# A change to a kernel

A Trainium2 kernel in raw Bass. Each change is traced through the code before it is run; then its result is given, and at the end why.

## The inputs

From the reference program:

~~~python
D_MODEL = 1024
BATCH = 1
SEQ = 256
DEPTH = 1
CHUNK = 64
N_MEM = 256
EPS = 1e-6
ROPE_THETA = 10000.0
RET_HEADS = 4
RET_DK = 64
RET_DV = 128
SWA_HEADS = 4
SWA_KV_HEADS = 2
SWA_DH = 64
SWA_WINDOW = 128
SWA_WIN_CHUNKS = SWA_WINDOW // CHUNK
MEM_HEADS = 4
MEM_DH = 64
N_EXPERTS = 32
TOP_K = 4
D_EXPERT = D_MODEL
SWIGLU_LIMIT = 7.0
SWIGLU_ALPHA = 1.702
MOE_BLOCK = 256
RET_QK_W = RET_HEADS * RET_DK
RET_V_W = RET_HEADS * RET_DV
SWA_Q_W = SWA_HEADS * SWA_DH
SWA_KV_W = SWA_KV_HEADS * SWA_DH
MEM_Q_W = MEM_HEADS * MEM_DH
MEM_KV_W = 2 * MEM_HEADS * MEM_DH
MIX_WIDTH = RET_V_W + SWA_Q_W + MEM_Q_W
IN_SPLITS = (RET_QK_W, RET_QK_W, RET_V_W, RET_V_W, SWA_Q_W, SWA_KV_W, SWA_KV_W, MEM_Q_W)
IN_WIDTH = RET_QK_W * 2 + RET_V_W * 2 + SWA_Q_W + SWA_KV_W * 2 + MEM_Q_W
kernel_name = "hybrid_retention_swa_memory_moe_block"
_drawn_inputs = setup_inputs
def setup_inputs(seed: int = 0) -> dict:
    key = jax.random.key(seed)
    ks = jax.random.split(key, 24)
    f32 = jnp.float32
    nrm = lambda k, shape, s: jax.random.normal(k, shape, f32) * s
    gain = lambda k, shape: 1.0 + 0.02 * jax.random.normal(k, shape, f32)
    x = jax.random.normal(ks[0], (BATCH, SEQ, D_MODEL), f32)
    mem = jax.random.normal(ks[1], (BATCH, N_MEM, D_MODEL), f32)
    offsets = jax.random.randint(ks[2], (BATCH, 1), 0, 64, dtype=jnp.int32) * CHUNK
    positions = (offsets + jnp.arange(SEQ, dtype=jnp.int32)[None, :]).astype(jnp.int32)
    return {
        "x": x,
        "mem": mem,
        "positions": positions,
        "g_mix": gain(ks[3], (DEPTH, D_MODEL)),
        "g_mem": gain(ks[4], (DEPTH, D_MODEL)),
        "w_in": nrm(ks[5], (DEPTH, D_MODEL, IN_WIDTH), D_MODEL ** -0.5),
        "w_mem_kv": nrm(ks[6], (DEPTH, D_MODEL, MEM_KV_W), D_MODEL ** -0.5),
        "swa_q_gain": gain(ks[7], (DEPTH, SWA_DH)),
        "swa_k_gain": gain(ks[8], (DEPTH, SWA_DH)),
        "swa_sinks": nrm(ks[9], (DEPTH, SWA_HEADS), 0.5),
        "mem_q_gain": gain(ks[10], (DEPTH, MEM_DH)),
        "mem_k_gain": gain(ks[11], (DEPTH, MEM_DH)),
        "w_out": nrm(ks[12], (DEPTH, MIX_WIDTH, D_MODEL), MIX_WIDTH ** -0.5),
        "g_ffn": gain(ks[13], (DEPTH, D_MODEL)),
        "w_router": nrm(ks[14], (DEPTH, D_MODEL, N_EXPERTS), D_MODEL ** -0.5),
        "b_router": nrm(ks[15], (DEPTH, N_EXPERTS), 0.01),
        "w_up": nrm(ks[16], (DEPTH, N_EXPERTS, D_MODEL, 2 * D_EXPERT), D_MODEL ** -0.5),
        "b_up": nrm(ks[17], (DEPTH, N_EXPERTS, 2 * D_EXPERT), 0.01),
        "w_down": nrm(ks[18], (DEPTH, N_EXPERTS, D_EXPERT, D_MODEL), D_EXPERT ** -0.5),
        "b_down": nrm(ks[19], (DEPTH, N_EXPERTS, D_MODEL), 0.01),
    }
def setup_inputs(seed=0):
    import zlib
    import numpy as np
    out = dict(_drawn_inputs(seed))
    spreads = {}
    factors = {'g_mem': 7.977,
     'swa_q_gain': 19.191,
     'swa_k_gain': 27.685,
     'swa_sinks': 8.0,
     'mem_q_gain': 6.196,
     'mem_k_gain': 5.577,
     'b_up': 36.727,
     'b_down': 42.49,
     'g_ffn': 4.505,
     'b_router': 7.242}
    for name, (base, spread) in spreads.items():
        noise = np.random.default_rng([zlib.crc32(name.encode()), seed]).standard_normal(out[name].shape)
        drawn = base * np.exp(spread * noise) if base else spread * noise
        out[name] = __import__('jax').numpy.asarray(drawn.astype(out[name].dtype))
    for name, factor in factors.items():
        out[name] = (out[name] * factor).astype(out[name].dtype)
    return out
~~~

## The kernel

This version passes the check below. Parts that the changes do not touch are left out, as marked.

~~~python
from contextlib import ExitStack
import numpy as np
import concourse.bass as bass
from concourse import mybir
P = 128
CHUNK = 64
EPS = 1e-6
ROPE_THETA = 10000.0
RET_HEADS, RET_DV = 4, 128
SWA_HEADS, SWA_KV_HEADS = 4, 2
MEM_HEADS = 4
DH = 64
TOP_K = 4
LIMIT = 7.0
ALPHA = 1.702
SCALE = DH ** -0.5
MASKED = -1e30
FAR = 1e9
GONE = 3.0e38
SLOTS = 64
RING = 12
SLOT_COLS = 4096
# ... lines 23 to 25 left out
ALU = mybir.AluOpType
ACT = mybir.ActivationFunctionType
AX_X = mybir.AxisListType.X
TWO_PI_HI = 6.28125
TWO_PI_MID = float(np.float32(np.round((2 * np.pi - TWO_PI_HI) * 2.0 ** 20) / 2.0 ** 20))
TWO_PI_LO = float(np.float32(2 * np.pi - TWO_PI_HI - TWO_PI_MID))
ROUND = 12582912.0
PI = float(np.float32(np.pi)) - 2.0 ** -22
CONST_WIDTHS = {"ident": P, "iota": SLOTS, "half": 2, "row": 18, "before": P, "inv": DH // 2, "band": 6, "dist": 3 * P}
CONST_AT = {}
CONST_COLS = 0
# ... lines 37 to 39 left out
KEPT_CONSTS, EARLY_CONSTS, NARROW_CONSTS = CONST_AT["row"][1], CONST_AT["before"][1], CONST_AT["band"][1]
ROW_WIDTHS = {"swa_q": DH, "swa_k": DH, "mem_q": DH, "mem_k": DH, "sinks": SWA_HEADS, "b_router": 32}
ROW_AT = {}
ROW_COLS = 0
# ... lines 44 to 46 left out
GAIN_ROWS = ROW_AT["sinks"][0]
def shape_constants(n_experts):
    c = np.zeros((P, CONST_COLS), np.float32)
    def put(name, a):
        lo, hi = CONST_AT[name]
        c[:a.shape[0], lo:hi] = a
# ... lines 53 to 72 left out
def layer_kernel(nc, x, mem, x_turned, mem_turned, positions, w_mq, w_in, w_mem_kv, small_params, w_out_rows, w_router, w_moe, b_up,
                 b_down, constants, out):
    _, S, D = x.shape
    E = w_router.shape[2]
    F = b_up.shape[2] // 2
    TILES = S // P
    KD = D // P
    KF = F // P
    PAIRS = E // 2
    BLOCKS = S // SLOTS
    N = 512
    MQ_BANKS = RV_BANKS = RET_O_BANKS = (2, 7)
    MIXED_BANKS = (0, 1, 3, 4)
    HEAD_BANKS = (5, 6, 0, 1)
    RET_BANKS = (2, 7, 3, 4)
    H2_BANKS, H2_LAST = (2, 7, 5, 6), 3
    ROUTE_BANKS, COUNT_BANKS = (2, 5), (2, 4)
    FIRST_GATHER_BANKS, GATHER_BANKS = (1, 3, 4, 4), (3, 1)
    DOWN_BANKS, TURN_BANKS, BACK_BANK = (0, 2), (0, 1), 2
    RESULT_BANKS = (4, 5, 6, 7)
    assert (S, D, F, E) == (256, 1024, 1024, P // 4) and mem.shape[1] == S
    MIX_CHUNKS = 8
    UP_CHUNKS = KD
    DOWN_CHUNKS = KF // 2
    PAIR_CHUNKS = UP_CHUNKS + DOWN_CHUNKS
    TWOS = PAIR_CHUNKS // 2
    assert RING == PAIR_CHUNKS
    FIRST_ORDER = (0, 1, 4, 5, 2, 3, 6, 7, 8, 9, 10, 11)
    SECOND_PIECES = {0: (3, 4), **{j: (0, 4, 8) for j in range(1, 6)}, 9: (3, 8)}
    THIRD_PIECES = (0, 3, 4, 8)
    LATE_SLOT = 10
    MOVED, MOVED_SLOT, MOVED_BANKS = 3 * 512, 9, (6, 7, 5)
    LATE_PIECES = ((2048, 4096), (0, 1024), (1024, 2048))
    TWO_LOADS = [int(sum(1 + (len(LATE_PIECES) - 1 if j == LATE_SLOT else j == LATE_SLOT + 1) + (len(SECOND_PIECES[j]) - 1 if j in SECOND_PIECES else 1)
                         for j in (2 * d, 2 * d + 1))) + (d in (0, MOVED_SLOT // 2)) for d in range(TWOS)]
    BDOWN_PAIR = 8
    WIDE = (4, 12)
    FIRST_PIECES = (0, 1, 2, 4, KD)
    GAIN_COLS = 3 * KD
    FILLING = 8
    with ExitStack() as ctx:
        def sb(name, shape, dt=F32):
            return ctx.enter_context(nc.sbuf_tensor(name, shape, dt))
        def sem(name):
            return ctx.enter_context(nc.semaphore(name))
        psum = ctx.enter_context(nc.psum_tensor("psum", [P, 8, N], F32))
# ... lines 119 to 121 left out
        at = [RING * SLOT_COLS]
        def carve(cols):
            at[0] += cols
            assert at[0] < everything.shape[1]
            return everything[:, at[0] - cols:at[0]]
        def tiles(a, t=TILES):
            return a.rearrange("p (t n) -> p t n", t=t)
        def taken(slot, *widths):
            at, parts = slot * SLOT_COLS, []
            for n in widths:
                parts.append(everything[:, at:at + n])
                at += n
            assert at <= (slot + 1) * SLOT_COLS
            return parts
        norm_gain = carve(GAIN_COLS)
        xy = carve(TILES * D).rearrange("p (t d) -> p t d", t=TILES)
# ... lines 138 to 144 left out
        rs_ffn = carve(TILES)
        sel_and_gated = carve(2 * TILES * P)
        sel, gated = (tiles(a) for a in (sel_and_gated[:, 0:TILES * P], sel_and_gated[:, TILES * P:]))
# ... lines 148 to 150 left out
        XT_cols, early_half, sig = carve(KD * P), carve(KF * P + D), carve(N)
        actT_cols, Y = early_half[:, 0:KF * P], early_half[:, KF * P:]
        XT, actT = (a.rearrange("p (k s) -> p k s", k=KD) for a in (XT_cols, actT_cols))
        glu, lin = Y[:, 0:N], Y[:, N:2 * N]
        def borrowed(buffer, *widths):
            at, parts = 0, []
            for n in widths:
                parts.append(buffer[:, at:at + n])
                at += n
            assert at <= buffer.shape[1]
            return parts
        angle, cos2, sin2, cosr, sinr, pos_f = borrowed(XT_cols, 4 * TILES * (DH // 2), *[TILES * DH] * 4, TILES)
        angle = angle.rearrange("p (a t n) -> p a t n", a=4, t=TILES)
        cos2, sin2, cosr, sinr = (tiles(a) for a in (cos2, sin2, cosr, sinr))
        pos_i = pos_f.bitcast(I32)
        wr, = borrowed(back_cols, KD * E)
        gain_rows, = borrowed(actT_cols, GAIN_ROWS)
        router, narrow_const, late_rows = borrowed(sig, TILES * E * 5 + SLOTS, NARROW_CONSTS - EARLY_CONSTS, ROW_COLS - GAIN_ROWS)
        wr = wr.rearrange("p (k e) -> p k e", k=KD)
        logits, chosen, spared, powers, spots = (tiles(router[:, i * TILES * E:(i + 1) * TILES * E]) for i in range(5))
        iota_one = router[:, TILES * E * 5:]
        ones, before = borrowed(sel_and_gated[:, TILES * P:], P, P)
        small, = borrowed(gatesT_cols, 256)
        dist, = borrowed(Y, CONST_COLS - NARROW_CONSTS)
        swa_gain, = borrowed(sig, 6 * DH)
        swa_gain = swa_gain.rearrange("p (h d) -> p h d", h=6)
        w_mq_sb, mem_sb = taken(0, KD * 256, TILES * D)
        w_mq_sb = w_mq_sb.rearrange("p (k n) -> p k n", k=KD)
        mem_sb = mem_sb.rearrange("p (t d) -> p t d", t=TILES)
        w_group = [everything[:, n * SLOT_COLS:(n + 1) * SLOT_COLS] for n in (1, 2, 3, 9)]
# ... lines 181 to 208 left out
        used = [0]
        def cols(n):
            used[0] += n
            assert used[0] <= small.shape[1]
            return small[:, used[0] - n:used[0]]
# ... lines 214 to 218 left out
        ss_ret, rs_ret = cols(8), cols(8)
        ss_half = cols(5)
        mem_max, mem_neg, mem_sum, mem_inv = cols(8), cols(8), cols(8), cols(8)
        swa_max, swa_neg, swa_sum, swa_sink, swa_inv = cols(8), cols(8), cols(8), cols(8), cols(8)
        minus_half = cols(16)
        posf = cols(TILES)
        top_v = cols(32).rearrange("p (t j) -> p t j", t=TILES)
        top_neg, top_sum, top_inv = cols(TILES), cols(TILES), cols(TILES)
        top_g = cols(8).rearrange("p (t j) -> p t j", t=TILES)
        count_f = cols(1)
        def constant(name):
            lo, hi = CONST_AT[name]
            return const[:, lo:hi] if hi <= KEPT_CONSTS else narrow_const[:, lo - EARLY_CONSTS:hi - EARLY_CONSTS]
        def parameter(name):
            lo, hi = ROW_AT[name]
            return gain_rows[:, lo:hi] if hi <= GAIN_ROWS else late_rows[:, lo - GAIN_ROWS:hi - GAIN_ROWS]
        ident = constant("ident")
        ones_ready = sem("ones_ready")
        const_in, x_in, mem_in = (
# ... lines 238 to 252 left out
        dve_step, pool_step = sem("dve_step"), sem("pool_step")
# ... lines 254 to 275 left out
        RET_READ, MEM_READ, SWA_READ = TILES, TILES + 1, TILES + 2
        cat_mem, cat_swa, ret_gated, ret_turned, cat_ret = (
            sem("cat_mem"), sem("cat_swa"), sem("ret_gated"), sem("ret_turned"), sem("cat_ret"))
        x2_half, h2_half, h2T_half, xt_first = sem("x2_half"), sem("h2_half"), sem("h2T_half"), sem("xt_first")
        mixed, x2_ready = sem("mixed"), sem("x2_ready")
        h2_turned, h2T_ready, routed, top_ready, top_exp = (
            sem("h2_turned"), sem("h2T_ready"), sem("routed"), sem("top_ready"), sem("top_exp"))
        chosen_ready, gates_ready, placed, count_ready = (
            sem("chosen_ready"), sem("gates_ready"), sem("placed"), sem("count_ready"))
        gates_turned, counted = sem("gates_turned"), sem("counted")
        sel_first = sem("sel_first")
        sel_ready, gated_ready, whose_ready = sem("sel_ready"), sem("gated_ready"), sem("whose_ready")
        biased, gathered, xt_ready = sem("biased"), sem("gathered"), sem("xt_ready")
        gathered_two = sem("gathered_two")
        moved = sem("moved")
        glu_ready, lin1_ready = sem("glu_ready"), sem("lin1_ready")
        sig_ready, act_ready = sem("sig_ready"), sem("act_ready")
        up_done = sem("up_done")
        up_read = sem("up_read")
        gatesT_ready, bdown_used = sem("gatesT_ready"), sem("bdown_used")
        gated_turned, back_ready = sem("gated_turned"), sem("back_ready")
        act_turned, actT_ready = sem("act_turned"), sem("actT_ready")
        y_half = sem("y_half")
        down_half, y_ready, combined, y_added = sem("down_half"), sem("y_ready"), sem("combined"), sem("y_added")
        def pair_used(q):
            return q * PAIR_CHUNKS + (MIX_CHUNKS + PAIR_CHUNKS)
        def last_half_in(n, i):
            if n == 0:
                return ((two_in[4],), (odd_in[4],), (two_in[5],), (quarters_in[0],))[i]
            return ((tenth_half_in,), (quarters_in[1],), (quarters_in[2],), (quarters_in[3], last_quarter_in))[i]
        block = ctx.enter_context(nc.Block())
        def overflowing(eng):
            eng.wait_ge(count_ready, 1)
            return eng.value_load(count_i[0:1, 0:1], min_val=0, max_val=S) > SLOTS
        def further_blocks(eng, pair):
            with eng.Fori(0, BLOCKS - 1) as b:
                with eng.Fori(0, PAIRS) as p:
                    pair(b * PAIRS + p, p)
        def x_piece(i):
            return slice((KD - FIRST_PIECES[i + 1]) * S, (KD - FIRST_PIECES[i]) * S + (0 if i else GAIN_COLS))
        @block.sync
        def _(sp):
# ... lines 318 to 322 left out
            for t in range(TILES):
                sp.dma_start(xy[:, t], x[0, t * P:(t + 1) * P, :]).then_inc(x_in[t], 16)
            sp.dma_start(pos_i, positions).then_inc(const_in, 16)
            sp.dma_start(gain_rows, small_params[:, 0:GAIN_ROWS]).then_inc(params_in, 16)
            sp.dma_start(late_rows, small_params[:, GAIN_ROWS:]).then_inc(params_in, 16)
            sp.dma_start(slots[0][:, 0:2048], w_mq).then_inc(w_mq_in, 16)
            sp.dma_start(memT_cols, mem_turned.rearrange("p k n -> p (k n)")).then_inc(memT_in, 16)
# ... lines 330 to 332 left out
            sp.dma_start(const, constants[:, 0:KEPT_CONSTS]).then_inc(const_in, 16)
            sp.dma_start(before, constants[:, KEPT_CONSTS:EARLY_CONSTS]).then_inc(const_in, 16)
            sp.dma_start(narrow_const, constants[:, EARLY_CONSTS:NARROW_CONSTS]).then_inc(const_in, 16)
            sp.dma_start(dist, constants[:, NARROW_CONSTS:]).then_inc(const_in, 16)
            for n in range(3):
                sp.dma_start(w_group[n], w_in[n]).then_inc(w_group_in[n], 16)
            sp.dma_start(wr, w_router[0].rearrange("(k p) e -> p k e", p=P)).then_inc(router_in, 16)
            def two_chunks(idx):
                return w_moe[bass.ds(idx, 1)].rearrange("o r c -> (o r) c")
            def two_of_pair(p, d):
                return two_chunks(p * (TWOS // 2) + d // 2)[:, d % 2 * 2 * SLOT_COLS:(d % 2 + 1) * 2 * SLOT_COLS]
            def chunk(n):
                return w_moe[n // 4, :, n % 4 * SLOT_COLS:(n % 4 + 1) * SLOT_COLS]
            def first_chunk(j):
                sp.dma_start(slots[j], chunk(j)).then_inc(two_in[j // 2], 16)
# ... lines 348 to 376 left out
            for half in range(2):
# ... lines 378 to 380 left out
                sp.dma_start(slots[11][:, part], chunk(11)[:, part]).then_inc(two_in[5], 16)
            sp.wait_ge(moved, len(MOVED_BANKS))
            sp.dma_start(slots[MOVED_SLOT][:, 0:MOVED], chunk(PAIR_CHUNKS)[:, 0:MOVED]).then_inc(two_in[0], 16)
            def wait_used(q, j):
                sp.wait_ge(slot_used, q * PAIR_CHUNKS + (MIX_CHUNKS - PAIR_CHUNKS + j + 1))
            def credit(d):
                for arrived in (odd_in[d],) if d < TWOS - 1 else (tenth_half_in, *quarters_in):
                    sp.sem_inc(arrived, 16)
            def second_pair():
# ... lines 390 to 402 left out
                for c0, c1 in zip(THIRD_PIECES, THIRD_PIECES[1:]):
# ... lines 404 to 412 left out
                    sp.dma_start(slots[0][:, part], chunk(2 * PAIR_CHUNKS)[:, part]
                                 ).then_inc(two_in[0] if c0 else second_half_in, 16)
            def pair(q, p, single=0, begun=(0, 0, 0)):
                for d in range(TWOS):
                    if d < single:
                        for i, done in enumerate((two_in[d], odd_in[d])):
                            if i >= begun[d]:
                                wait_used(q, 2 * d + i)
                                sp.dma_start(slots[2 * d + i], chunk(q * PAIR_CHUNKS + 2 * d + i)).then_inc(done, 16)
                    else:
                        wait_used(q, 2 * d + 1)
                        sp.dma_start(two_slots[d], two_of_pair(p, d)).then_inc(two_in[d], 16)
                        credit(d)
            def pair_in_thirds(q, p):
                for g in range(TWOS // 2):
                    d = 2 * g
                    wait_used(q, 2 * d + 3)
                    sp.dma_start(four_slots[g], two_chunks(p * (TWOS // 2) + g)).then_inc(two_in[d], 16)
                    sp.sem_inc(two_in[d + 1], 16)
                    credit(d)
                    credit(d + 1)
            def pair_before_last():
                q = PAIRS - 2
                for i, done in enumerate((two_in[0], odd_in[0])):
                    wait_used(q, i)
                    sp.dma_start(slots[i], chunk(q * PAIR_CHUNKS + i)).then_inc(done, 16)
                for d in range(1, TWOS - 2):
                    wait_used(q, 2 * d + 1)
# ... lines 441 to 464 left out
            def store_result():
                for n in range(2):
                    for t in range(TILES):
                        sp.wait_ge(y_added, 2 * n + t + 1)
                        sp.dma_start(out[0, t * P:(t + 1) * P, n * N:(n + 1) * N], xy[:, t, n * N:(n + 1) * N]
                                     ).then_inc(out_written, 16)
# ... lines 471 to 487 left out
            def step(ins):
                count[0] += 1
                ins.then_inc(pool_step, 1)
                pool.wait_ge(pool_step, count[0])
            nc.gpsimd.memset(ones, 1.0).then_inc(ones_ready, 1)
            step(nc.gpsimd.memset(minus_half, -0.5))
            def root(name, summed, done, ss, rs, width):
                n = ss.shape[1]
                pool.wait_ge(summed, done)
                step(nc.gpsimd.tensor_scalar(ss, ss, 1.0 / width, EPS, ALU.mult, ALU.add))
                nc.gpsimd.tensor_tensor(rs, ss, minus_half[:, 0:n], ALU.pow).then_inc(rstd[name], 1)
# ... lines 499 to 521 left out
            def row_squares(name, src, ss, arrived, other):
                for t in range(TILES):
                    act.wait_ge(arrived[t], 16)
                    if t > 0:
                        act.wait_ge(squares[name], t)
                    nc.scalar.activation(other, src[:, t], ACT.Square, accum_out=ss[:, t:t + 1]
                                         ).then_inc(squares[name], 1)
# ... lines 529 to 561 left out
            def take_rv(t):
                act.wait_ge(rv_done, t + 1)
                nc.scalar.activation(rv[:, t], psum[:, RV_BANKS[t]], ACT.Copy, scale=rs_x[:, t:t + 1]
                                     ).then_inc(rv_ready, 1)
# ... lines 566 to 572 left out
            def gate_sigmoid(t):
                act.wait_ge(rg_done, t + 1)
                nc.scalar.activation(rg[:, t], psum[:, 3 + t], ACT.Sigmoid, scale=rs_x[:, t:t + 1]).then_inc(rg_sig, 1)
# ... lines 576 to 620 left out
            def square_half(c):
                n, t = c // 2, c % 2
                if n == 1:
                    act.wait_ge(squares["ffn"], t + 1)
                parts = ((0, N // 2, x2_half, 1), (N // 2, N, x2_ready, 4)) if c == 3 else ((0, N, x2_ready, c + 1),)
                for i, (lo, hi, ready, value) in enumerate(parts):
                    act.wait_ge(ready, value)
                    spare = XT_cols[:, t * N + lo:t * N + hi]
                    nc.scalar.activation(spare, xy[:, t, n * N + lo:n * N + hi], ACT.Square, scale=D ** -0.5,
                                         accum_out=ss_half[:, c + i:c + i + 1]).then_inc(squares["ffn"], 1)
# ... lines 631 to 650 left out
            def pair(q, bdown=False):
                for i in range(2):
                    act.wait_ge(glu_ready, 2 * q + (i + 1))
                    nc.scalar.activation(sig, glu, ACT.Sigmoid, scale=ALPHA).then_inc(sig_ready, 1)
                    if i == 0:
                        act.wait_ge(gated_turned, q + 1)
                        nc.scalar.activation(back, psum[:, BACK_BANK, 0:256].rearrange("p (t n) -> p t n", t=TILES), ACT.Copy
                                             ).then_inc(back_ready, 1)
                    elif bdown:
                        act.wait_ge(act_ready, 2 * q + 2)
                        act.dma_start(Y[0:E, :], b_down[0]).then_inc(expert_biases_in, 16)
                    act.wait_ge(act_turned, 2 * q + (i + 1))
                    nc.scalar.activation(actT[:, 4 * i:4 * i + 4],
                                         psum[:, TURN_BANKS[i]].rearrange("p (k s) -> p k s", k=4), ACT.Copy
                                         ).then_inc(actT_ready, 1)
                for n in range(2):
                    if n == 0:
                        act.wait_ge(down_half, q + 1)
                        if bdown:
                            act.wait_ge(bdown_used, 1)
                    else:
                        act.wait_ge(slot_used, pair_used(q))
                    parts = ((0, N // 2, y_half), (N // 2, N, y_ready)) if n == 1 else ((0, N, y_ready),)
                    for lo, hi, ready in parts:
                        nc.scalar.activation(Y[:, n * N + lo:n * N + hi], psum[:, DOWN_BANKS[n], lo:hi], ACT.Copy
                                             ).then_inc(ready, 1)
# ... lines 677 to 685 left out
        def _(dve):
            V = nc.vector
            count = [0]
            def step(ins):
                count[0] += 1
                ins.then_inc(dve_step, 1)
                dve.wait_ge(dve_step, count[0])
            def turned_gain(dst, src, gain0, k0, kn, n):
                g = norm_gain[:, gain0 + k0:gain0 + k0 + kn].unsqueeze(2).to_broadcast([P, kn, n])
                return V.tensor_tensor(dst, src.rearrange("p (k n) -> p k n", k=kn), g, ALU.mult)
# ... lines 696 to 722 left out
            for t in range(TILES):
                V.tensor_scalar(cosr[:, t], cos2[:, t], rs_x[:, t:t + 1], None, ALU.mult)
                last = V.tensor_scalar(sinr[:, t], sin2[:, t], rs_x[:, t:t + 1], None, ALU.mult)
            last.then_inc(rotation_ready, 1)
            def heads(a, n):
                return a.rearrange("p (h d) -> p h d", h=n)
            def per_head(a, n, width=DH):
                return a.unsqueeze(2).to_broadcast([P, n, width])
            def over_heads(a, n):
                return a.unsqueeze(1).to_broadcast([P, n, a.shape[1]])
            def head_sums(name, src, ss, done, n):
                dve.wait_ge(squares[name], done)
                V.tensor_reduce(ss, heads(src, n), AX_X, ALU.add).then_inc(sums[name], 1)
            def normed(dst, src, rs, row_rs, n):
                step(V.tensor_scalar(rs, rs, row_rs, None, ALU.mult))
                return V.tensor_tensor(heads(dst, n), heads(src, n), per_head(rs, n), ALU.mult)
# ... lines 739 to 751 left out
            def rotate(dst, src, swapped, cos, sin, n):
                src, dst, swapped = heads(src, n), heads(dst, n), heads(swapped, n)
                for lo, hi in ((0, 32), (32, 64)):
                    last = V.tensor_tensor(swapped[:, :, lo:hi], src[:, :, 32 - lo:64 - lo],
                                           over_heads(sin[:, lo:hi], n), ALU.mult)
                step(last)
                step(V.tensor_tensor(dst, src, over_heads(cos, n), ALU.mult))
                return V.tensor_tensor(dst, dst, swapped, ALU.add)
# ... lines 760 to 777 left out
            def gate(t):
                dve.wait_ge(rg_sig, t + 1)
                V.scalar_tensor_tensor(out=rg[:, t], in0=psum[:, 3 + t], scalar=rs_x[:, t:t + 1], in1=rg[:, t],
                                       op0=ALU.mult, op1=ALU.mult).then_inc(rg_ready, 1)
# ... lines 782 to 794 left out
            def by_chunk(a):
                return a.rearrange("p (c m) -> p c m", m=CHUNK)
# ... lines 797 to 828 left out
            def add_mixed(c):
                n, t = c // 2, c % 2
                dve.wait_ge(mixed, c + 1)
                parts = ((0, N, x2_ready),) if c < 3 else ((0, N // 2, x2_half), (N // 2, N, x2_ready))
                for lo, hi, ready in parts:
                    part = xy[:, t, n * N + lo:n * N + hi]
                    V.tensor_tensor(part, psum[:, MIXED_BANKS[c], lo:hi], part, ALU.add).then_inc(ready, 1)
            def take_h2(c):
                i, t = c // 2, c % 2
# ... lines 838 to 848 left out
            def choose(t):
                dve.wait_ge(routed, t + 1)
                dve.wait_ge(rstd["ffn"], t + 1)
                step(V.scalar_tensor_tensor(out=logits[:, t], in0=psum[:, ROUTE_BANKS[t], 0:E], scalar=rs_ffn[:, t:t + 1],
                                            in1=parameter("b_router"), op0=ALU.mult, op1=ALU.add))
                step(V.max(top_v[:, t, 0:8], logits[:, t]))
                step(V.match_replace(spared[:, t], top_v[:, t].rearrange("p (a b) -> p a b", b=8)[:, :, 0:TOP_K],
                                     logits[:, t], -GONE))
                V.tensor_scalar(chosen[:, t], spared[:, t], -GONE, None, ALU.is_equal).then_inc(chosen_ready, 1)
                V.tensor_scalar(top_neg[:, t:t + 1], top_v[:, t, 0:1], -1.0, None, ALU.mult).then_inc(top_ready, 1)
            def weigh(t):
                dve.wait_ge(top_exp, t + 1)
                step(V.reciprocal(top_inv[:, t:t + 1], top_sum[:, t:t + 1]))
                V.scalar_tensor_tensor(out=gates[:, t], in0=powers[:, t], scalar=top_inv[:, t:t + 1], in1=chosen[:, t],
                                       op0=ALU.mult, op1=ALU.mult).then_inc(gates_ready, 1)
            def build_whose(p):
                V.tensor_scalar(whose.rearrange("p (e s) -> p e s", e=2),
                                constant("half").unsqueeze(2).to_broadcast([P, 2, SLOTS]), constant("row")[:, bass.ds(p, 1)], None,
                                ALU.is_equal).then_inc(whose_ready, 1)
            def place_and_select(t):
                dve.wait_ge(placed, t + 1)
                step(V.scalar_tensor_tensor(out=spots[:, t], in0=psum[:, COUNT_BANKS[t], 64:64 + E], scalar=1.0,
                                            in1=chosen[:, t], op0=ALU.add, op1=ALU.mult))
                for e in range(2):
                    last = V.tensor_scalar(sel[:, t, e * SLOTS:(e + 1) * SLOTS], iota_one, spots[:, t, e:e + 1],
                                           rs_ffn[:, t:t + 1], ALU.is_equal, ALU.mult)
                last.then_inc((sel_first, sel_ready)[t], 1)
            V.memset(top_v[:, :, 8:8 + TOP_K], GONE)
            V.tensor_scalar(iota_one, constant("iota"), 1.0, None, ALU.add)
            build_whose(0)
            add_mixed(0)
            add_mixed(1)
            take_h2(0)
            take_h2(1)
            add_mixed(2)
            take_h2(2)
            choose(0)
            place_and_select(0)
# ... lines 887 to 892 left out
            def build_sel(q):
                for t in range(TILES):
                    for e in range(2):
                        last = V.tensor_scalar(sel[:, t, e * SLOTS:(e + 1) * SLOTS], constant("iota"),
                                               place[:, t, bass.ds(2 * q + e, 1)], rs_ffn[:, t:t + 1],
                                               ALU.is_equal, ALU.mult)
                last.then_inc(sel_ready, 1)
            def build_gated(q, p):
                for t in range(TILES):
                    for e in range(2):
                        last = V.tensor_scalar(gated[:, t, e * SLOTS:(e + 1) * SLOTS], constant("iota"),
                                               place[:, t, bass.ds(2 * q + e, 1)], gates[:, t, bass.ds(2 * p + e, 1)],
                                               ALU.is_equal, ALU.mult)
                last.then_inc(gated_ready, 1)
            def take_gathered(q, i, banks=GATHER_BANKS):
                dve.wait_ge(gathered, 2 * q + (i + 1))
                turned_gain(XT[:, 4 * i:4 * i + 4], psum[:, banks[i]], 2 * KD, 4 * i, 4, P).then_inc(xt_ready, 1)
            for b in range(BLOCKS):
                last = V.tensor_scalar(place[:, :, b * E:(b + 1) * E], spots, -1.0 - b * SLOTS, None, ALU.add)
            step(last)
            weigh(1)
            dve.wait_ge(gathered_two, 1)
            turned_gain(XT[:, 0:2], psum[:, FIRST_GATHER_BANKS[0], 0:2 * P], 2 * KD, 0, 2, P).then_inc(xt_first, 1)
            dve.wait_ge(gathered, 1)
            turned_gain(XT[:, 2:4], psum[:, FIRST_GATHER_BANKS[1], 2 * P:4 * P], 2 * KD, 2, 2, P).then_inc(xt_ready, 1)
            dve.wait_ge(counted, 1)
            step(V.tensor_reduce(count_f, psum[:, 4, 256:256 + E], AX_X, ALU.max))
            V.tensor_copy(count_i, count_f[0:1]).then_inc(count_ready, 1)
            take_gathered(0, 1, FIRST_GATHER_BANKS[2:])
            def pair(q, p, first=False):
                if not first:
                    for i in range(2):
                        take_gathered(q, i)
                build_sel(q + 1)
                if not first:
                    dve.wait_ge(back_ready, q)
                build_gated(q, p)
                for i in range(2):
                    dve.wait_ge(up_done, 4 * q + (2 * i + 1))
                    V.tensor_scalar(glu, psum[:, i], LIMIT, None, ALU.min).then_inc(glu_ready, 1)
                    dve.wait_ge(up_done, 4 * q + (2 * i + 2))
                    V.tensor_scalar(lin, psum[:, 2 + i], LIMIT, -LIMIT, ALU.min, ALU.max).then_inc(up_read, 1)
                    dve.wait_ge(up_read, 2 * q + (i + 1))
                    V.scalar_tensor_tensor(out=lin, in0=lin, scalar=1.0, in1=glu, op0=ALU.add, op1=ALU.mult
                                           ).then_inc(lin1_ready, 1)
                    dve.wait_ge(lin1_ready, 2 * q + (i + 1))
                    dve.wait_ge(sig_ready, 2 * q + (i + 1))
                    V.tensor_tensor(sig, lin, sig, ALU.mult).then_inc(act_ready, 1)
                    if i == 0:
                        dve.wait_ge(act_ready, 2 * q + 1)
                        dve.wait_ge(biased, q + 1)
                        build_whose(p + 1)
            def add_result(done):
                for c in range(4):
                    n, t = c // 2, c % 2
                    dve.wait_ge(combined, done - 3 + c)
                    part = xy[:, t, n * N:(n + 1) * N]
                    V.tensor_tensor(part, psum[:, RESULT_BANKS[c]], part, ALU.add).then_inc(y_added, 1)
            pair(0, 0, first=True)
            with dve.Fori(1, PAIRS) as q:
# ... lines 953 to 959 left out
        def _(pe):
            def turn(dst, src):
                n = src.shape[0]
                return pe.transpose(dst, src, ident[0:n, 0:n])
# ... lines 964 to 982 left out
            for t in range(TILES):
# ... lines 984 to 988 left out
                mm.then_inc(mkv_done, 1)
            def project(n, t, b, done, steps=range(KD), used=0):
                pe.wait_ge(w_group_in[n], 16)
                for k in steps:
                    mm = pe.matmul(psum[:, b], hT[:, k, t * P:(t + 1) * P], w_group_sb[n][:, k],
                                   start=k == 0, stop=k == KD - 1)
                    if used and k == steps[0]:
                        mm.then_inc(slot_used, used)
                if k == KD - 1:
                    mm.then_inc(done, 1)
            project(0, 0, 3, rqk_done, used=3)
            project(0, 1, 4, rqk_done)
            pe.wait_ge(mq_ready, 1)
            project(1, 0, RV_BANKS[0], rv_done, used=1)
            def turn_heads(src, b, groups, done):
                for g in range(groups):
                    for t in range(TILES):
                        c = g * 256 + t * P
                        mm = turn(psum[:, b, c:c + P], src(t, g))
                mm.then_inc(done, 1)
            pe.wait_ge(const_in, 16 * 5)
            pe.wait_ge(mk_ready, 2)
# ... lines 1011 to 1046 left out
            def score_ret(g):
                for b in range(2):
                    for h in (2 * g, 2 * g + 1):
                        r = DH * (h % 2)
                        if h == 3 and b == 0:
                            pe.wait_ge(rg_ready, 2)
                        mm = pe.matmul(psum[:, RET_BANKS[h], b * 256:256 + b * P], rkT[r:r + DH, g, b * P:(b + 1) * P],
                                       rqT[r:r + DH, g, b * P:2 * P], start=True, stop=True)
                        if b == 1:
                            mm.then_inc(ret_scored, 1)
                        elif h == 0:
                            mm.then_inc(slot_used, 1)
# ... lines 1059 to 1106 left out
            def mix(c, steps):
                n, t = c // 2, c % 2
                for i in steps:
                    k = (6, 7, 4, 5, 0, 1, 2, 3)[i]
                    if i == 4 and n == 0:
                        pe.wait_ge(cat_ret, t + 1)
                    mm = pe.matmul(psum[:, MIXED_BANKS[c]], catT[:, k, t * P:(t + 1) * P],
                                   w_out_sb[n][:, k], start=i == 0, stop=i == KD - 1)
                    if c == 3 and i in (3, 5):
                        mm.then_inc(half_used, 1)
                if i == KD - 1:
                    mm.then_inc(mixed, 1)
# ... lines 1119 to 1135 left out
            def route(t, steps=range(KD)):
                for k in steps:
                    if t == 1 and k == 4:
                        pe.wait_ge(h2T_half, 1)
                    elif k % 4 == 0 or (t == 1 and k == 6):
                        pe.wait_ge(h2T_ready, 2 * (k // 4) + t + 1)
                    mm = pe.matmul(psum[:, ROUTE_BANKS[t], 0:E], hT[:, k, t * P:(t + 1) * P], wr[:, k],
                                   start=k == 0, stop=k == KD - 1)
                if k == KD - 1:
                    mm.then_inc(routed, 1)
            def count(t):
                here = psum[:, COUNT_BANKS[t], 64:64 + E]
                if t == 1:
                    pe.matmul(here, ones, chosen[:, 0], start=True, stop=False)
                pe.wait_ge(chosen_ready, t + 1)
                pe.matmul(here, before, chosen[:, t], start=t == 0, stop=True).then_inc(placed, 1)
            pe.wait_ge(swaPT_ready, 4)
            pe.wait_ge(w_out_in[0], 16)
# ... lines 1154 to 1180 left out
            def bias(p, banks, start=False):
                for n in banks:
                    rows = slice(n * E, (n + 1) * E)
                    mm = pe.matmul(psum[:, n], whose[rows, :], bup_rows[rows, :], start=start, stop=False,
                                   skip_group_check=True)
                return mm
            def gather(q, ks=range(KD), banks=GATHER_BANKS):
                pe.wait_ge(sel_ready, q + 1)
                for k in ks:
                    c = (k % 4) * P
                    for t in range(TILES):
                        mm = pe.matmul(psum[:, banks[k // 4], c:c + P], xy[:, t, k * P:(k + 1) * P], sel[:, t],
                                       start=t == 0, stop=t == TILES - 1)
                    if k % 4 == 3:
                        mm.then_inc(gathered, 1)
            def gather_first(t, ks, done=None):
                pe.wait_ge((sel_first, sel_ready)[t], 1)
                for k in ks:
                    c = (k % 4) * P
                    mm = pe.matmul(psum[:, FIRST_GATHER_BANKS[k // 2], c:c + P], xy[:, t, k * P:(k + 1) * P], sel[:, t],
                                   start=t == 0 and k == ks[0], stop=t == 1, skip_group_check=True)
                if t == 1:
                    mm.then_inc(done, 1)
            gather_first(0, range(2))
            gather_first(0, range(2, KD // 2))
            count(1)
            pe.wait_ge(expert_biases_in, 16 * 4)
            pe.wait_ge(whose_ready, 1)
            bias(0, (0, 2), start=True)
            gather_first(1, range(2), gathered_two)
            gather_first(1, range(2, KD // 2), gathered)
            def count_all():
                pe.matmul(psum[:, 4, 256:256 + E], ones, chosen[:, 0], start=True, stop=False)
                pe.matmul(psum[:, 4, 256:256 + E], ones, chosen[:, 1], start=False, stop=True).then_inc(counted, 1)
            def turn_gates():
                pe.wait_ge(count_ready, 1)
                pe.wait_ge(gates_ready, TILES)
                for t in range(TILES):
                    mm = turn(psum[0:E, 4, t * P:(t + 1) * P], gates[:, t])
                mm.then_inc(gates_turned, 1)
            def combine(q, cs=range(4), start=False):
                pe.wait_ge(back_ready, q + 1)
                for c in cs:
                    n, t = c // 2, c % 2
                    pe.wait_ge(y_ready, 2 * q + (n + 1))
                    pe.matmul(psum[:, RESULT_BANKS[c]], back[:, t], Y[:, n * N:(n + 1) * N], start=start, stop=False,
                              skip_group_check=True).then_inc(combined, 1)
            def combine_bdown(cs):
                pe.wait_ge(gatesT_ready, 1)
                pe.wait_ge(expert_biases_in, 16 * 5)
                for c in cs:
                    n, t = c // 2, c % 2
                    mm = pe.matmul(psum[:, RESULT_BANKS[c]], gatesT[0:E, t], Y[0:E, n * N:(n + 1) * N], start=False, stop=False,
                                   skip_group_check=True)
                if c == 3:
                    mm.then_inc(bdown_used, 1)
            def turn_act(q, i):
                pe.wait_ge(act_ready, 2 * q + (i + 1))
                for k in range(4):
                    mm = turn(psum[:, TURN_BANKS[i], k * P:(k + 1) * P], sig[:, k * P:(k + 1) * P])
                mm.then_inc(act_turned, 1)
            def wait_chunk(q, j, first, second=False):
                if first:
                    if j % 2 == 0:
                        pe.wait_ge(two_in[j // 2], 16 * (len(LATE_PIECES) + 2) if j == LATE_SLOT else 32)
                elif j % 2 == 0:
                    if j == 0 and not second:
                        pe.wait_ge(second_half_in, 32)
                    pieces = 0 if j or second else len(THIRD_PIECES) - 3
                    pe.wait_ge(two_in[j // 2], q * 16 + 16 * (TWO_LOADS[j // 2] - 1 + pieces))
                elif j < PAIR_CHUNKS - 1:
                    pe.wait_ge(odd_in[j // 2], q * 16)
# ... lines 1253 to 1281 left out
            def pair(q, p, first=False, second=False, bdown=False, next_too=False, last_one=False, own=False):
                half = UP_CHUNKS // 2
                order = FIRST_ORDER[:UP_CHUNKS] if first else range(UP_CHUNKS)
                if not first:
# ... lines 1286 to 1293 left out
                    bias(p, (0, 2), start=True)
                    pe.wait_ge(xt_ready, 2 * q + (2 if at_once else 1))
                    if at_once:
                        bias(p, (1, 3), start=True).then_inc(biased, 1)
                for place, j in enumerate(order):
                    if j == 2 and (second or last_one):
                        if second:
                            gather(q, range(KD // 2, KD))
                        combine(q - 1, (2, 3) if second else range(4), start=second)
                        pe.wait_ge(xt_ready, 2 * q + 2)
                        bias(p, (1, 3), start=True).then_inc(biased, 1)
                    if first and j == 0:
                        pe.wait_ge(xt_first, 1)
                    elif first and j == 1:
                        pe.wait_ge(xt_ready, 1)
                    elif first and j == 2:
                        pe.wait_ge(xt_ready, 2)
                    if j == UP_CHUNKS - 1:
                        if first:
# ... lines 1313 to 1321 left out
                    for i in range(1 if first and j == 0 else 2):
# ... lines 1323 to 1339 left out
                            if last and i == 1:
                                mm.then_inc(up_done, 1)
                        if i == 0 and (first and 0 < j < 6 or second and j == 0):
                            mm.then_inc(half_used, 1)
                        if first and i == 0 and j == half + 1:
                            pe.wait_ge(count_ready, 1)
                            gather_first(0, range(KD // 2, KD))
                            gather_first(1, range(KD // 2, KD), gathered)
                        elif first and i == 0 and j == 1:
                            count_all()
                        elif first and i == 0 and j == 2:
                            turn_gates()
                    if not last:
                        mm.then_inc(slot_used, 1)
                    if first and j == half - 2:
                        pe.wait_ge(early_half_in, 16)
                        for part in range(2):
                            for e in range(2):
                                r = e * SLOTS
                                column = (2 * part + e) * N
                                pe.matmul(psum[r:r + SLOTS, 2 * part], XT[:, 1, r:r + SLOTS],
                                          early_half[:, column:column + N], start=False, stop=False,
                                          skip_group_check=True)
                pe.wait_ge(back_ready, q + 1)
                if last_one:
                    last_down(q)
                    return
                for i in range(DOWN_CHUNKS):
# ... lines 1368 to 1379 left out
                    if first and UP_CHUNKS + i == MOVED_SLOT:
                        pe.wait_ge(moved, 2 * len(MOVED_BANKS))
                    for n in range(2):
                        if not first and i == DOWN_CHUNKS - 2 and n == 1:
# ... lines 1384 to 1424 left out
def by_rows(w):
    k, n = w.shape[0] // P, w.shape[1]
    return w.reshape(k, P, n).transpose(1, 0, 2).reshape(P, k * n)
def up_chunks(w):
    e, d, n = w.shape
    w = w.reshape(e // 2, 2, d // (2 * P), 2, P, 2, 2, n // 4).transpose(0, 6, 2, 4, 3, 5, 1, 7)
    return w.reshape(e // 2, d // P, P, 2 * n)
def down_chunks(w):
    e, f, n = w.shape
    w = w.reshape(e // 2, 2, f // (2 * P), 2, P, 2, n // 2).transpose(0, 2, 4, 5, 3, 1, 6)
    return w.reshape(e // 2, f // (2 * P), P, 4 * n)
def in_order(up, down):
    chunks = np.concatenate([up, down], 1)
    a, j, r, c = chunks.shape
    return chunks.reshape(a * j // 4, 4, r, c).transpose(0, 2, 1, 3).reshape(a * j // 4, r, 4 * c)
def turned_rows(x):
    n, d = x.shape
    return x.reshape(n, d // P, P).transpose(2, 1, 0)
def kernel(**inputs):
# ... lines 1444 to 1462 left out
    args = [nc.dram_tensor(f"in_{name}", a.shape, mybir.dt.from_np(a.dtype), kind="ExternalInput").ap()
            for name, a in arrays.items()]
    out = nc.dram_tensor("out_0", arrays["x"].shape, F32, kind="ExternalOutput").ap()
# ... lines 1466 to 1469 left out
~~~

## The check

Each version is built for the chip and then run in the instruction-level simulator with its race detector on. The run must end, and the outputs must be finite and agree with the reference within bounds. A version can fail by a data race, a semaphore race, a deadlock, NaN or inf, wrong values, a read of memory that it has not written, or a refusal by the build. The simulator fills memory that was never written with NaN and refuses most reads of bytes that still belong to an earlier tile. The race detector takes semaphore waits and drains, with what follows from them, as order. Queue order serves between TensorE's matmuls and transposes, except in the row-tile case below; on another engine it does not order a compute instruction's write after an earlier compute instruction's read, whatever the distance. It also counts as data races, when nothing orders them, two engines on one PSUM bank and 32-partition quadrant, reads included; two matmuls from different row tiles of one tiling mode into one bank and quadrant; and two Pool instructions in which different Q7 cores both read or both write the same 16 partitions, the cores being counted from each operand's start partition. A wait on an engine's compute instruction covers its earlier compute instructions. Most reads of SBUF or PSUM bytes last written under another tensor's name are refused, padding included.

## Change 1, to the kernel above

~~~diff
--- before.py
+++ after.py
@@ -87,7 +87,8 @@
     RET_BANKS = (2, 7, 3, 4)
     H2_BANKS, H2_LAST = (2, 7, 5, 6), 3
     ROUTE_BANKS, COUNT_BANKS = (2, 5), (2, 4)
-    FIRST_GATHER_BANKS, GATHER_BANKS = (1, 3, 4, 4), (3, 1)
+    FIRST_ROWS = (0,), (2, 3), (1,)
+    FIRST_GATHER_BANKS, GATHER_BANKS = (1, 4, 3, 3, 4, 4, 4, 4), (3, 1)
     DOWN_BANKS, TURN_BANKS, BACK_BANK = (0, 2), (0, 1), 2
     RESULT_BANKS = (4, 5, 6, 7)
     assert (S, D, F, E) == (256, 1024, 1024, P // 4) and mem.shape[1] == S
@@ -165,10 +166,9 @@
         pos_i = pos_f.bitcast(I32)
         wr, = borrowed(back_cols, KD * E)
         gain_rows, = borrowed(actT_cols, GAIN_ROWS)
-        router, narrow_const, late_rows = borrowed(sig, TILES * E * 5 + SLOTS, NARROW_CONSTS - EARLY_CONSTS, ROW_COLS - GAIN_ROWS)
+        router, narrow_const, late_rows = borrowed(sig, TILES * E * 5, NARROW_CONSTS - EARLY_CONSTS, ROW_COLS - GAIN_ROWS)
         wr = wr.rearrange("p (k e) -> p k e", k=KD)
         logits, chosen, spared, powers, spots = (tiles(router[:, i * TILES * E:(i + 1) * TILES * E]) for i in range(5))
-        iota_one = router[:, TILES * E * 5:]
         ones, before = borrowed(sel_and_gated[:, TILES * P:], P, P)
         small, = borrowed(gatesT_cols, 256)
         dist, = borrowed(Y, CONST_COLS - NARROW_CONSTS)
@@ -225,6 +225,7 @@
         top_v = cols(32).rearrange("p (t j) -> p t j", t=TILES)
         top_neg, top_sum, top_inv = cols(TILES), cols(TILES), cols(TILES)
         top_g = cols(8).rearrange("p (t j) -> p t j", t=TILES)
+        rs_chosen = cols(2 * TILES).rearrange("p (t e) -> p t e", t=TILES)
         count_f = cols(1)
         def constant(name):
             lo, hi = CONST_AT[name]
@@ -286,7 +287,7 @@
         sel_first = sem("sel_first")
         sel_ready, gated_ready, whose_ready = sem("sel_ready"), sem("gated_ready"), sem("whose_ready")
         biased, gathered, xt_ready = sem("biased"), sem("gathered"), sem("xt_ready")
-        gathered_two = sem("gathered_two")
+        gathered_part = sem("gathered_part")
         moved = sem("moved")
         glu_ready, lin1_ready = sem("glu_ready"), sem("lin1_ready")
         sig_ready, act_ready = sem("sig_ready"), sem("act_ready")
@@ -856,6 +857,8 @@
                                      logits[:, t], -GONE))
                 V.tensor_scalar(chosen[:, t], spared[:, t], -GONE, None, ALU.is_equal).then_inc(chosen_ready, 1)
                 V.tensor_scalar(top_neg[:, t:t + 1], top_v[:, t, 0:1], -1.0, None, ALU.mult).then_inc(top_ready, 1)
+                dve.wait_ge(chosen_ready, t + 1)
+                step(V.tensor_scalar(rs_chosen[:, t], chosen[:, t, 0:2], rs_ffn[:, t:t + 1], None, ALU.mult))
             def weigh(t):
                 dve.wait_ge(top_exp, t + 1)
                 step(V.reciprocal(top_inv[:, t:t + 1], top_sum[:, t:t + 1]))
@@ -867,14 +870,14 @@
                                 ALU.is_equal).then_inc(whose_ready, 1)
             def place_and_select(t):
                 dve.wait_ge(placed, t + 1)
+                for e in range(2):
+                    last = V.tensor_scalar(sel[:, t, e * SLOTS:(e + 1) * SLOTS], constant("iota"),
+                                           psum[:, COUNT_BANKS[t], 64 + e:65 + e], rs_chosen[:, t, e:e + 1],
+                                           ALU.is_equal, ALU.mult)
+                last.then_inc((sel_first, sel_ready)[t], 1)
                 step(V.scalar_tensor_tensor(out=spots[:, t], in0=psum[:, COUNT_BANKS[t], 64:64 + E], scalar=1.0,
                                             in1=chosen[:, t], op0=ALU.add, op1=ALU.mult))
-                for e in range(2):
-                    last = V.tensor_scalar(sel[:, t, e * SLOTS:(e + 1) * SLOTS], iota_one, spots[:, t, e:e + 1],
-                                           rs_ffn[:, t:t + 1], ALU.is_equal, ALU.mult)
-                last.then_inc((sel_first, sel_ready)[t], 1)
             V.memset(top_v[:, :, 8:8 + TOP_K], GONE)
-            V.tensor_scalar(iota_one, constant("iota"), 1.0, None, ALU.add)
             build_whose(0)
             add_mixed(0)
             add_mixed(1)
@@ -911,14 +914,15 @@
                 last = V.tensor_scalar(place[:, :, b * E:(b + 1) * E], spots, -1.0 - b * SLOTS, None, ALU.add)
             step(last)
             weigh(1)
-            dve.wait_ge(gathered_two, 1)
-            turned_gain(XT[:, 0:2], psum[:, FIRST_GATHER_BANKS[0], 0:2 * P], 2 * KD, 0, 2, P).then_inc(xt_first, 1)
-            dve.wait_ge(gathered, 1)
-            turned_gain(XT[:, 2:4], psum[:, FIRST_GATHER_BANKS[1], 2 * P:4 * P], 2 * KD, 2, 2, P).then_inc(xt_ready, 1)
+            for i, (ks, done) in enumerate(zip(FIRST_ROWS, (xt_first, xt_ready, xt_first))):
+                dve.wait_ge(gathered if i == 2 else gathered_part, 1 if i == 2 else i + 1)
+                k, kn = ks[0], len(ks)
+                turned_gain(XT[:, k:k + kn], psum[:, FIRST_GATHER_BANKS[k], k * P:(k + kn) * P], 2 * KD, k, kn, P
+                            ).then_inc(done, 1)
             dve.wait_ge(counted, 1)
             step(V.tensor_reduce(count_f, psum[:, 4, 256:256 + E], AX_X, ALU.max))
             V.tensor_copy(count_i, count_f[0:1]).then_inc(count_ready, 1)
-            take_gathered(0, 1, FIRST_GATHER_BANKS[2:])
+            take_gathered(0, 1, FIRST_GATHER_BANKS[3:])
             def pair(q, p, first=False):
                 if not first:
                     for i in range(2):
@@ -1197,19 +1201,20 @@
                 pe.wait_ge((sel_first, sel_ready)[t], 1)
                 for k in ks:
                     c = (k % 4) * P
-                    mm = pe.matmul(psum[:, FIRST_GATHER_BANKS[k // 2], c:c + P], xy[:, t, k * P:(k + 1) * P], sel[:, t],
+                    mm = pe.matmul(psum[:, FIRST_GATHER_BANKS[k], c:c + P], xy[:, t, k * P:(k + 1) * P], sel[:, t],
                                    start=t == 0 and k == ks[0], stop=t == 1, skip_group_check=True)
                 if t == 1:
                     mm.then_inc(done, 1)
-            gather_first(0, range(2))
-            gather_first(0, range(2, KD // 2))
+            for ks in FIRST_ROWS:
+                gather_first(0, ks)
             count(1)
             pe.wait_ge(expert_biases_in, 16 * 4)
             pe.wait_ge(whose_ready, 1)
             bias(0, (0, 2), start=True)
-            gather_first(1, range(2), gathered_two)
-            gather_first(1, range(2, KD // 2), gathered)
+            for ks, done in zip(FIRST_ROWS, (gathered_part, gathered_part, gathered)):
+                gather_first(1, ks, done)
             def count_all():
+                pe.wait_ge(xt_first, 2)
                 pe.matmul(psum[:, 4, 256:256 + E], ones, chosen[:, 0], start=True, stop=False)
                 pe.matmul(psum[:, 4, 256:256 + E], ones, chosen[:, 1], start=False, stop=True).then_inc(counted, 1)
             def turn_gates():
@@ -1353,6 +1358,7 @@
                         mm.then_inc(slot_used, 1)
                     if first and j == half - 2:
                         pe.wait_ge(early_half_in, 16)
+                        pe.wait_ge(xt_first, 2)
                         for part in range(2):
                             for e in range(2):
                                 r = e * SLOTS
~~~

### Trace

1. The diff, in order.
- Constants: `FIRST_ROWS = (0,), (2, 3), (1,)`. `FIRST_GATHER_BANKS` is now indexed by row: k=0 in bank 1, k=1 in bank 4, k=2,3 in bank 3, k=4..7 in bank 4.
- `iota_one` is removed from the carving of `sig`.
- `rs_chosen` takes 4 columns of `small`.
- `gathered_two` becomes `gathered_part`.
- `choose` adds a wait on `chosen_ready` and a `tensor_scalar` into `rs_chosen`.
- `place_and_select` builds `sel` straight from PSUM counts. The `spots` op moves after the increment of `sel_first`/`sel_ready`.
- DVE's first XT pieces become three, raising `xt_first`, `xt_ready`, `xt_first`.
- `take_gathered(0, 1, ...)` uses `FIRST_GATHER_BANKS[3:]`.
- PE's `gather_first` calls loop over `FIRST_ROWS`.
- `count_all` and the early-half matmuls wait on `xt_first` 2.

2. Does the new selection compute the same thing? Before, `spots = (count + 1) * chosen` was compared with iota + 1, times rs. Now count is compared with iota, times `rs * chosen`. For chosen = 1 both match at iota = count. For chosen = 0 the new factor is 0, and the old spot of 0 matched no iota + 1 ≥ 1. The results are equal.

3. Operands of the new `sel` op: iota in SBUF, a `[P, 1]` fp32 scalar in PSUM and a `[P, 1]` fp32 scalar in SBUF. The Trainium skill's PSUM page says pointer scalars do not count against the one PSUM tensor input, and its DVE page asks only that two pointer scalars share a dtype. Both are fp32, so the operand is legal.

4. `rs_chosen`: is its input landed? `choose` waits `rstd["ffn"]` at t + 1, then `dve.wait_ge(chosen_ready, t + 1)` covers `chosen[:, t]`. The write is wrapped in `step`, so the later scalar read is ordered. The printed `cols` calls from `ss_ret` onward come to 158 before and 162 after, of 256. Lines 214 to 218 are left out, but growth is 4 columns.

5. Bank 2, t = 0. `sel_first` now rises before the `spots[:, 0]` read of bank 2 cols 64:96. The next PE write there is `bias(0, (0, 2), start=True)`. Before it, `count(1)` waits `chosen_ready` 2, which comes from `choose(1)`. Its call lies in left-out lines 887 to 892, but the printed calls put `choose(0)` and `place_and_select(0)` ahead of them. A wait on a DVE instruction covers its earlier ones, and the `spots` op is a `step`. That closes bank 2.

6. Bank 4, t = 1. `COUNT_BANKS[1]` = 4, so `count(1)` puts its result in bank 4 cols 64:96. DVE waits `placed` 2, then issues two `sel` ops; the second carries `then_inc(sel_ready, 1)`. Only after that comes `step(V.scalar_tensor_tensor(out=spots[:, 1], in0=psum[:, 4, 64:96] ...))`.

PE, after `bias`, runs `gather_first(1, (0,))` into bank 1, `gather_first(1, (2, 3))` into bank 3 and `gather_first(1, (1,))` into `psum[:, 4, 128:256]`. Each waits only `pe.wait_ge(sel_ready, 1)`. Is there another wait between the `spots` read and that bank 4 write? The calls for rows 0, 2 and 3 contain none but the same `sel_ready` 1. The `spots` op raises only `dve_step`, which PE does not wait for in these lines. `xt_first` and `xt_ready` waits come later, in `pair`.

So DVE's read of bank 4 and PE's write to bank 4, both on all four quadrants, have no order. The columns are disjoint, but the PSUM page counts collision per bank and quadrant. The earlier code read `spots` before `sel_ready` and put rows 0 to 3 in banks 1 and 3, so both halves of this pairing are new. The suspicion stands.

7. Accumulation bits in bank 4. PE order is: `gather_first(0, (0,))`, `(2, 3)`, then `(1,)` with `start=True` into bank 4 cols 128:256. Then `count(1)` issues `pe.matmul(here, ones, chosen[:, 0], start=True, stop=False)` in bank 4. By the PSUM page a first matmul clears the bits of the whole 2 KiB bank over the written quadrants. Token rows of tile 0 for k=1 then sit with clear bits. `gather_first(1, (1,))` has `start=False` and overwrites them, so XT row 1 loses every token from tile 0. That is a second fault, giving finite wrong values. `skip_group_check=True` is on the gathers but not on `count`; whether the builder objects to `count`'s start inside that open region is not shown by the code.

8. DVE's new pieces: i=0 waits `gathered_part` 1 (k=0, bank 1), i=1 waits 2 (k=2,3, bank 3 cols 256:512), i=2 waits `gathered` 1 (k=1, bank 4 cols 128:256). PE's increments are 1, 2 on `gathered_part` and 1 on `gathered`, in that order. `xt_first` reaches 2 and `xt_ready` 1. The ranges match the writes.

9. Deadlock? `count_all` waits `xt_first` 2, which needs only the three gathers already issued and `weigh(1)`. DVE's `counted` wait comes after both `xt_first` increments. No cycle appears. The same wait keeps `count_all` off bank 4 while DVE reads row 1. `turn_gates` waits `count_ready`, and the k=4..7 gathers also follow `count_ready`. `take_gathered(0, 1, FIRST_GATHER_BANKS[3:])` takes element 4, which is bank 4, where those rows lie.

10. Early-half matmuls read `XT[:, 1]`, written by piece i=2, and the added `xt_first` 2 wait covers it. The order of reads at j=0 and j=1 depends partly on left-out lines 1323 to 1339, so nothing is claimed there.

11. Weighing: two faults stand. The bank 4 pairing of step 6 is unordered on every schedule and should be reported during the run. The lost partial sum of step 7 is just as certain but would be seen only in the comparison at the end. A refusal by the group check cannot be shown. The forecast is a data race on PSUM bank 4 between the `spots[:, 1]` read and the gather of row 1.

Verdict before the run: it fails with a data race (chance of passing: 3 in 100).

### Result

The version failed with a data race.

~~~text
PsumBankConflict: PSUM bank conflict (core 0): PE WRITE(psum) and the earlier DVE READ(psum) both use PSUM bank 4, partitions 0-31, and nothing orders them: the earlier instruction is DVE instruction #167 and engine PE is only synchronized with DVE instructions through #166.
Prior Instruction I-1183 : DVE TensorScalarPtr out=[dt.float32@everything_set+56786:[[57048, 128], [1, 32]]] in=[dt.float32@psum_set+2112:[[4096, 128], [1, 32]], 1, dt.float32@everything_set+56594:[[57048, 128], [1, 32]]] op0=AluOpType.add reverse0=False op1=AluOpType.mult reverse1=False apply_transpose=False is_tensor_scalar_addr=False is_scalar_tensor_tensor=True is_tensor_tensor_scan=False negate_second_output=False  update:S[dve_step]++1
Current Instruction I-1951 :  PE Matmult wait:S[sel_ready]>=1 out=[dt.float32@psum_set+2176:[[4096, 128], [1, 128]]] in=[dt.float32@everything_set+52786:[[57048, 128], [1, 128]], dt.float32@everything_set+50328:[[57048, 128], [1, 128]]] start_tensor_calc=False stop_tensor_calc=True tile_size=(128, 128) tile_position=(0, 0)  update:S[gathered]++1
~~~

## Trying a fix

Step 6 found it: DVE #167 (I-1183) is the `spots` read of bank 4, while PE's I-1951, row 1's gather, knows #166 through `sel_ready`. Step 7's cleared sum needs mending too. Both row 1 gathers must follow `count(1)` and that read; `xt_first` 1 supplies this without another semaphore.

~~~diff
--- before.py
+++ after.py
@@ -167,5 +167,5 @@
         wr, = borrowed(back_cols, KD * E)
         gain_rows, = borrowed(actT_cols, GAIN_ROWS)
-        router, narrow_const, late_rows = borrowed(sig, TILES * E * 5, NARROW_CONSTS - EARLY_CONSTS, ROW_COLS - GAIN_ROWS)
+        router, narrow_const, late_rows = borrowed(sig, 6 * DH, NARROW_CONSTS - EARLY_CONSTS, ROW_COLS - GAIN_ROWS)
         wr = wr.rearrange("p (k e) -> p k e", k=KD)
         logits, chosen, spared, powers, spots = (tiles(router[:, i * TILES * E:(i + 1) * TILES * E]) for i in range(5))
@@ -1206,5 +1206,5 @@
                 if t == 1:
                     mm.then_inc(done, 1)
-            for ks in FIRST_ROWS:
+            for ks in FIRST_ROWS[:2]:
                 gather_first(0, ks)
             count(1)
@@ -1212,6 +1212,9 @@
             pe.wait_ge(whose_ready, 1)
             bias(0, (0, 2), start=True)
-            for ks, done in zip(FIRST_ROWS, (gathered_part, gathered_part, gathered)):
-                gather_first(1, ks, done)
+            for ks in FIRST_ROWS[:2]:
+                gather_first(1, ks, gathered_part)
+            pe.wait_ge(xt_first, 1)
+            gather_first(0, FIRST_ROWS[2])
+            gather_first(1, FIRST_ROWS[2], gathered)
             def count_all():
                 pe.wait_ge(xt_first, 2)
~~~

DVE raises `xt_first` 1 after the `spots` step and needs only row 0, already issued, so no cycle arises. Row 1's two gathers then start and finish with no clear between. A hidden fault is mended too: dropping `iota_one` moved `narrow_const` to column 320 of `sig`, under the 384 columns of `swa_gain`, reaching `late_rows`; `6 * DH` restores the offset, total at most 512. Left-out lines remain the risk. Chance of passing: 88 in 100.

The patched version passed the check.

The run confirms that the race is gone and the values agree; it was not run on a chip, and no hunk was tested alone. The patch cures the fault. "needs only row 0" is false: `xt_first` 1 also follows `weigh(1)`, which waits for `top_exp`. Given up are row 1's tile 0 matmul before `count(1)` and its overlap with DVE's work up to `xt_first` 1. A semaphore raised by the `spots` step would wait for less.

## Why change 1 failed

The check's rule decides the case, and the message repeats it: two engines on one PSUM bank and quadrant need an order, reads included. Before the change, `spots` was read before `sel_ready` rose, and rows 0 to 3 used banks 1 and 3, so neither half of the pairing existed.

The second rule is the PSUM page's: a matmul that starts a group clears the written-bits of its bank over the quadrants it writes, so no such matmul may come between the two parts of another sum in that bank and those quadrants.

The third is plain arithmetic: names laid over one buffer must not share columns while both are in use, and `swa_gain` takes 6*64 = 384 columns of `sig`.

A chip is exposed too: the PSUM page says such overlap raises `PSUM_COLLISION` even on disjoint columns, with wrong read data. How often the timing meets it is not run.

The trace in hindsight. The forecast was right. Step 6 decided it, naming the same pair as the message. Step 7's lost partial sum was not run by itself; the patched version lacks it, since both row 1 matmuls follow `count(1)` with no start of another group in bank 4 between them. One fault was missed: dropping `iota_one` shrinks `router` from 384 to 320 columns, so `swa_gain` overlaps `narrow_const` and part of `late_rows`, and likely spoils values; this was not run, and the lines that fill `swa_gain` are left out. The patched version restores the offset. Steps 4, 5 and 10 touch left-out lines; step 5 assumes the place of `choose(1)`. The group-check doubt of step 7 did not come true: the failing version was built, and its run reached row 1's second matmul, which PE issues after `count(1)`.

To carry over. When an increment is moved ahead of a PSUM read and a matmul target is moved between banks, list every read of the new bank issued after the semaphore the matmul waits on, by bank and quadrant rather than column. When a carved piece shrinks, recheck every other name laid over the same buffer.
